# A change to a kernel

A Trainium2 kernel in Tile. Each change is traced through the code before it is run; then its result is given, and at the end why.

## The inputs

From the reference program:

~~~python
D_MODEL = 1024
BATCH = 1
SEQ = 1024
DEPTH = 1
DEC_BATCH = 8
DEC_SEQ = 1
PAST_LEN = 8192
PAGE_SIZE = 128
N_HEADS = 8
HEAD_DIM_K = 128
HEAD_DIM_V = 128
QK_DIM = N_HEADS * HEAD_DIM_K
V_DIM = N_HEADS * HEAD_DIM_V
QKV_DIM = 2 * QK_DIM + V_DIM
SHORT_CONV = 4
CHUNK = 64
CONF_DIM = D_MODEL // 2
CONF_CONV = 31
D_FF = 2816
FFN_CONV = 3
IN_COLS = QKV_DIM + V_DIM + 2 * N_HEADS + 2 * CONF_DIM + 2 * D_MODEL
NORM_EPS = 1e-6
kernel_name = "hybrid_gated_deltanet_conformer_convffn_step"
_first_inputs = setup_inputs
_narrow_inputs = setup_inputs
~~~

The reference program's inputs, by name, type and shape:

~~~text
x_prompt: float32 [1, 1024, 1024]
x_sample: float32 [8, 1, 1024]
state_delta: float32 [1, 8, 8, 128, 128]
state_qkv_conv: float32 [1, 8, 3, 3072]
state_conf_conv: float32 [1, 8, 30, 512]
state_ffn_conv: float32 [1, 8, 2, 5632]
norm_mix_w: float32 [1, 1024]
w_in: float32 [1, 1024, 7184]
conv_qkv_w: float32 [1, 4, 3072]
a_log: float32 [1, 8]
dt_bias: float32 [1, 8]
delta_norm_w: float32 [1, 128]
w_o_delta: float32 [1, 1024, 1024]
conf_conv_w: float32 [1, 31, 512]
conf_conv_b: float32 [1, 512]
conf_ln_w: float32 [1, 512]
conf_ln_b: float32 [1, 512]
w_o_conf: float32 [1, 512, 1024]
w_out: float32 [1, 1024, 1024]
norm_ffn_w: float32 [1, 1024]
w_up: float32 [1, 1024, 5632]
ffn_conv_w: float32 [1, 3, 5632]
ffn_conv_b: float32 [1, 5632]
w_down: float32 [1, 2816, 1024]
norm_final_w: float32 [1024]
~~~

## The kernel

This version passes the check below. Parts that the changes do not touch are left out, as marked.

~~~python
from contextlib import ExitStack
import numpy as np
import concourse.bass as bass
import concourse.tile as tile
from concourse import mybir
F32 = mybir.dt.float32
F32R = mybir.dt.float32r
I32 = mybir.dt.int32
AF = mybir.ActivationFunctionType
ALU = mybir.AluOpType
PSUM = bass.MemoryType.PSUM
DRAM = bass.MemoryType.DRAM
P = 128
D = 1024
KT = D // P
T = 1024
NB = 8
NT = T + NB
TH = 344
NTH = 3
NH = 8
NC = T // P
HB = 32
CONF = 512
CI = CONF // P
CW = 31
SC = 4
FF = 2816
NF = FF // P
FW = 3
EPS = 1e-6
MAGIC = 1597463007.0
# ... lines 33 to 37 left out
C_MEAN = C_X0 + 256
C_N = C_MEAN + 128
# ... lines 40 to 42 left out
C_ALL = C_SUF + 128
IN_SHAPES = dict(
# ... lines 45 to 47 left out
    const=(P, C_ALL), cqw=(P, NH, 3, SC), ccw=(P, CI, CW), ccv=(P, 3, CI), cfw=(P, 2 * NF, FW), cfb=(P, 2 * NF),
    nrm=(P, 3, KT), dnw=(P, 1), bab=(16, 1), alog=(1, NH),
# ... lines 50 to 55 left out
def body(tc, I, O):
    nc = tc.nc
    top = ExitStack()
    R = dict(reuse_waits="tile")
    def mul(out, a, b):
        nc.vector.tensor_tensor(out=out, in0=a, in1=b, op=ALU.mult)
    def add(out, a, b):
        nc.vector.tensor_tensor(out=out, in0=a, in1=b, op=ALU.add)
    def sub(out, a, b):
        nc.vector.tensor_tensor(out=out, in0=a, in1=b, op=ALU.subtract)
    def stt(out, a, s, b, op0, op1):
        nc.vector.scalar_tensor_tensor(out=out, in0=a, scalar=s, in1=b, op0=op0, op1=op1)
    def split(hi, lo, x):
        nc.scalar.copy(hi, x)
        sub(lo, x, hi.bitcast(F32))
    with top:
        top.enter_context(tc.manual_schedule(engines={mybir.EngineType.PE}))
        dram = top.enter_context(tc.tile_pool(name="dram", bufs=1, space=DRAM))
        cp = top.enter_context(tc.tile_pool(name="const", bufs=1, side="left", **R))
        wp = top.enter_context(tc.tile_pool(name="wp", bufs=2, side="left", **R))
        ap = top.enter_context(tc.tile_pool(name="act", bufs=1, side="left", **R))
        mmp = top.enter_context(tc.tile_pool(name="mmp", bufs=2, space=PSUM, **R))
        const = cp.tile([P, C_N], F32, name="const")
        ident = const[:, C_ID:C_ID + P]
        ones = cp.tile([P, P], F32, name="ones")
        nc.vector.memset(ones, 1.0)
        M1 = const[:, C_M1:C_M1 + P]
        M2 = const[:, C_M2:C_M2 + P]
        X0c = const[:, C_X0:C_X0 + 256]
        meanm = const[:, C_MEAN:C_MEAN + P]
        nrm = cp.tile([P, 3, KT], F32, name="nrm")
        th = [(t * TH, TH, TH if t < 2 else T - 2 * TH) for t in range(NTH)]
        def rsqrt(out, x, pool, shape, iters=3):
            t = pool.tile(shape, F32, tag="rs_t", name="rs_t")
            nc.vector.tensor_scalar(out=out.bitcast(I32), in0=x.bitcast(I32), scalar1=-0.5, scalar2=MAGIC,
                                    op0=ALU.mult, op1=ALU.add)
            for _ in range(iters):
# ... lines 93 to 113 stand in the diff
                wlist += [I["wga"][h - 1], I["wga"][h]]
            else:
                wlist += [I["wb"][h // 2], I["wa"][h // 2]]
            if h > 0:
                wlist.append(I["wz"][h - 1])
            wlist += [I["wk"][h], I["wq"][h], I["wv"][h]]
        wlist.append(I["wz"][NH - 1])
# ... lines 121 to 126 stand in the diff
            lo = pool.tile([P, kt, P], F32R, tag=ltag, name="wlo", bufs=bufs)
# ... lines 128 to 138 stand in the diff
                wstate["ready"].append(load_w(wlist[wstate["i"]], wp))
                wstate["i"] += 1
            return wstate["ready"].pop(0)
        bg = []
        def tick():
            for job in list(bg):
                if job["wait"] > 1:
                    job["wait"] -= 1
                    continue
                try:
                    job["wait"] = int(2 * (next(job["gen"]) or 1))
# ... lines 150 to 157 stand in the diff
            while not job["done"]:
                tick()
        def gemm(ps, w, rhs, kt, sel=None):
            wh, wl = w
            rh, rl = rhs
            parts = ((wh, rh), (wl, rh), (wh, rl))
# ... lines 164 to 170 stand in the diff
                                 stop=k == kt - 1 and i == 2)
                if n % 4 == 3:
                    tick()
        def mmtile():
            return mmp.tile([P, TH], F32, tag="mm", name="mm")
        cst = ExitStack()
        cf = cst.enter_context(tc.tile_pool(name="conf", bufs=1, side="left", **R))
        hhi = [ap.tile([P, KT, TH], F32R, tag=f"ahi{t}", name=f"hhi{t}") for t in range(NTH)]
# ... lines 179 to 197 stand in the diff
                nc.tensor.matmul(rb[:, o:o + n], r[0:n, j:j + 1].to_broadcast([n, P]), ident[0:n, 0:n],
                                 start=True, stop=True)
            return rb[:, 0:w]
        cqw = cp.tile([P, NH, 3, SC], F32, name="cqw")
        ccw = cp.tile([P, CI, CW], F32, name="ccw")
        ccv = cp.tile([P, 3, CI], F32, name="ccv")
        dnw = cp.tile([P, 1], F32, name="dnw")
        bab = cp.tile([16, 1], F32, name="bab")
        alog = cp.tile([P, NH], F32, name="alog")
        d_gc = dram.tile([2, NH * NC, P], F32, name="d_gc")
        d_dec = dram.tile([2, NB, NH], F32, name="d_dec")
        d_og = dram.tile([2, NH, P, T], F32, name="d_og")
        d_c = dram.tile([CI, P, T], F32, name="d_c")
        d_ga = dram.tile([KT, P, NT], F32, name="d_ga")
        d_gb = dram.tile([KT, P, NT], F32, name="d_gb")
        d_ch = dram.tile([2, CI, P, NT], F32, name="d_ch")
# ... lines 214 to 222 left out
        sgp = hs.enter_context(tc.tile_pool(name="sgp", bufs=4, side="right", **R))
        hstk = ExitStack()
        flags = dict()
        Xs = []
        hp = hstk.enter_context(tc.tile_pool(name="hp", bufs=1, side="right", **R))
        pst = hs.enter_context(tc.tile_pool(name="pst", bufs=3, space=PSUM, **R))
        psc = hs.enter_context(tc.tile_pool(name="psc", bufs=1, space=PSUM, **R))
        qpo = hp.tile([P, 24, SC - 1], F32, name="qpo")
        cpo = cf.tile([P, CI, CW - 1], F32, name="cpo")
        tt = hp.tile([P, NC, P], F32, name="tt")
# ... lines 233 to 239 stand in the diff
                ((hp, "zT", 2), (hp, "zT", 2), (hp, "pt", 2), (hp, "kt", 1))
# ... lines 241 to 329 stand in the diff
            cum = hp.tile([P, 3, P], F32, tag="kt", name="cum")
            nc.sync.dma_start(cum.rearrange("p a b -> p (a b)"), I["const"][:, C_TRI:C_ALL])
            tri, mid, suf = cum[:, 0], cum[:, 1], cum[:, 2]
            def carve(*sh):
                n = int(np.prod(sh))
# ... lines 335 to 337 left out
            btp = trp()
            btv = btp[:, 0:144].rearrange("p (c e) -> p c e", e=16)
            for c in range(NC):
                nc.tensor.transpose(btv[:, c, :], bas[:, c * P:(c + 1) * P], ident[0:16, 0:16])
            nc.tensor.transpose(btv[0:NB, NC, :], bas[:, T:NT], ident[0:16, 0:16])
            yield 2
            bt = carve(NC + 1, 16)
            nc.vector.memset(bt[:, NC, :], 0.0)
            nc.vector.tensor_copy(bt[:, 0:NC, :], btv[:, 0:NC, :])
            nc.vector.tensor_copy(bt[0:NB, NC, :], btv[0:NB, NC, :])
# ... lines 348 to 354 stand in the diff
            nc.scalar.activation(e, ab, AF.Exp, scale=-1.0)
            nc.vector.tensor_scalar(out=s, in0=e, scalar1=2.0, scalar2=None, op0=ALU.add)
            nc.vector.reciprocal(out=s2, in_=s)
            mul(s, e, s2)
            mul(s2, s, s)
            nc.vector.tensor_scalar(out=pl, in0=s2, scalar1=1.0 / 17, scalar2=None, op0=ALU.mult)
            for d in (15, 13, 11, 9, 7, 5, 3):
                stt(pl, pl, 1.0 / d, s2, ALU.add, ALU.mult)
            stt(pl, pl, 1.0, s, ALU.add, ALU.mult)
            nc.vector.tensor_scalar(out=e, in0=al, scalar1=0.0, scalar2=None, op0=ALU.max)
            stt(pl, pl, 2.0, e, ALU.mult, ALU.add)
            stt(g, pl, -1.0, ng.unsqueeze(1).to_broadcast(sh), ALU.mult, ALU.mult)
# ... lines 367 to 378 left out
            for i, src in enumerate((gcc, gam)):
                rp = trp()
                nc.tensor.transpose(rp[0:NG, 0:P], src.rearrange("p h c -> p (h c)"), ident)
                gr = carve(P)[0:NG]
# ... lines 383 to 392 left out
        def qkv_tile(h, j, dst, sq):
            w = cqw[:, h, j, :]
            raws = []
            def ev(t, ps, t0, n, npr):
                raw = hp.tile([P, SC - 1 + TH], F32, tag="raw", name="raw", bufs=2)
# ... lines 398 to 408 left out
                for i in (2, 1, 0):
                    stt(d, raw[:, i:i + npr], w[:, i:i + 1], d, ALU.mult, ALU.add)
                nc.scalar.activation(d, d, AF.Silu)
            tiles3([(next_w(), ev)])
        def z_tile(h, dst):
            def ev(t, ps, t0, n, npr):
                nc.scalar.activation(dst[:, t0:t0 + npr], ps[:, 0:npr], AF.Silu)
                if t == 2:
                    nc.scalar.activation(zdec[:, h, :], ps[:, npr:n], AF.Silu)
            tiles3([(next_w(), ev)])
        def glu_tiles(i):
            u = cf.tile([P, CW - 1 + T], F32, tag="u", name="u")
            stc = cf.tile([P, NB, CW], F32, tag="stc", name="stc")
# ... lines 422 to 438 stand in the diff
            nc.sync.dma_start(O["cs"][i], stc)
            acc = cf.tile([P, T], F32, tag="cacc", name="cacc")
            nc.scalar.activation(acc, u[:, CW - 1:CW - 1 + T], AF.Identity, bias=ccv[:, 0, i:i + 1],
                                 scale=ccw[:, i, CW - 1:CW])
            for j in range(CW - 1):
                for o in (0, 512):
                    stt(acc[:, o:o + 512], u[:, j + o:j + o + 512], ccw[:, i, j:j + 1], acc[:, o:o + 512], ALU.mult, ALU.add)
                    yield 1 + (j % 3 == 0)
            nc.sync.dma_start(d_c[i], acc)
            mul(stc, stc, ccw[:, i, :].unsqueeze(1).to_broadcast([P, NB, CW]))
            nc.vector.tensor_reduce(out=cdec[:, i, :], in_=stc, op=ALU.add, axis=mybir.AxisListType.X)
            nc.vector.tensor_scalar(out=cdec[:, i, :], in0=cdec[:, i, :], scalar1=ccv[:, 0, i:i + 1], scalar2=None,
                                    op0=ALU.add)
        CP = NT // 4
        def conf_norm():
            for q in range(4):
                t0 = q * CP
                c = cf.tile([P, CI, CP], F32, tag="u", name="c")
                scr = cf.tile([P, 3, CP], F32, tag="cacc", name="cscr")
                s, acc, sq = scr[:, 0], scr[:, 1], scr[:, 2]
                npr = min(CP, T - t0)
# ... lines 460 to 474 left out
                rb = yield from col_rsqrt_g(cf, trp, trp, acc, CP, 1.0 / CONF)
                for i in range(CI):
                    stt(c[:, i, :], c[:, i, :], ccv[:, 1, i:i + 1], rb, ALU.mult, ALU.mult)
                    nc.scalar.activation(c[:, i, :], c[:, i, :], AF.Silu, bias=ccv[:, 2, i:i + 1])
                    oh = cf.tile([P, CP], F32R, tag="stc" if i % 2 else "coh", name="chh")
                    ol = cf.tile([P, CP], F32R, tag="sb" if i % 2 else "col", name="cll")
                    split(oh, ol, c[:, i, :])
                    for x, v in enumerate((oh, ol)):
                        nc.sync.dma_start(d_ch[x, i, :, t0:t0 + CP], v.bitcast(F32))
                    yield
# ... lines 485 to 491 stand in the diff
            tiles3([(next_w(), gate_ev(dst))])
        cs = [slice(c * P, (c + 1) * P) for c in range(NC)]
        def sumsq(src, ss):
            for half in range(2):
                g = trp()
                gv = g.rearrange("p (c i) -> p c i", i=P)
                for i in range(4):
                    nc.tensor.transpose(gv[:, i, :], src[:, cs[half * 4 + i]], ident)
# ... lines 500 to 504 left out
        def delta_a(X):
            h, kT = X["h"], X["kT"]
# ... lines 507 to 512 left out
            sc = hp.tile([P, 4, NC], F32, tag="sc", name="sc", bufs=2)
            brk, c1, nc1g, rqs = [sc[:, i, :] for i in range(4)]
# ... lines 515 to 519 left out
            while h > 0 and "qdone" not in Xs[h - 1]:
# ... lines 521 to 523 left out
            gr = hp.tile([P, NC, P], F32, tag="gr", name="gr")
            nc.sync.dma_start(gr.rearrange("p c i -> p (c i)"),
                              d_gc[0, h * NC:(h + 1) * NC].rearrange("c i -> (c i)").unsqueeze(0).broadcast_to([P, T]))
            yield 2
            while h > 0 and "dt" not in Xs[h - 1]:
                yield
            am = hp.tile([P, NC, P], F32, tag="am", name="am")
# ... lines 531 to 540 stand in the diff
                gv = g.rearrange("p (c i) -> p c i", i=P)
                for i in range(4):
                    c = half * 4 + i
                    nc.tensor.matmul(gv[:, i, :], kT[:, cs[c]], kT[:, cs[c]], start=True, stop=True)
                for i in range(4):
                    c = half * 4 + i
                    stt(am[:, c, :], gv[:, i, :], c1[:, c:c + 1], am[:, c, :], ALU.mult, ALU.mult)
                yield
            for b in range(4):
                nc.sync.dma_start(d_a[b].rearrange("c i j -> i c j"),
                                  am[HB * b:HB * (b + 1), :, HB * b:HB * (b + 1)])
# ... lines 552 to 572 left out
                nc.sync.dma_start(dt[HB * b:HB * (b + 1)].rearrange("p c r -> p (c r)"),
                                  d_x[:, b].rearrange("i c r -> i (c r)"))
            yield 14 if h == NH - 1 else 22 if h == 0 else 18
            X.update(dt=dt, d_x=d_x)
        def delta_q(X):
# ... lines 578 to 592 stand in the diff
            yield 3
            for half in range(2):
                g = trp()
                gv = g.rearrange("p (c i) -> p c i", i=P)
                for i in range(4):
                    c = half * 4 + i
                    nc.tensor.matmul(gv[:, i, :], kT[:, cs[c]], qT[:, cs[c]], start=True, stop=True)
                mul(pt[:, 4 * half:4 * half + 4, :], gv, pt[:, 4 * half:4 * half + 4, :])
                yield
            ss = hp.tile([P, NC], F32, tag="ss", name="ss")
            yield from sumsq(qT, ss)
            nc.vector.tensor_scalar(out=ss, in0=ss, scalar1=EPS, scalar2=None, op0=ALU.add)
# ... lines 605 to 611 stand in the diff
                yield
            am, pt = X["am"], X["pt"]
            brk, c1, nc1g, rqs = X["sc"]
            kt = hp.tile([P, NC, P], F32, tag="kt", name="kt")
            vs = hp.tile([P, NC, P], F32, tag="vs", name="vs")
            for src, dst, scl in ((vT, vs, brk), (kT, kt, eg[:, h, :])):
                for half in range(2):
                    g = trp()
                    gv = g.rearrange("p (c i) -> p c i", i=P)
                    for i in range(4):
                        nc.tensor.transpose(gv[:, i, :], src[:, cs[half * 4 + i]], ident)
# ... lines 623 to 635 left out
            zs = hp.tile([P, NC, HB], F32, tag="zs", name="zs")
            xs = hp.tile([P, NC, HB], F32, tag="xs", name="xs")
            ev, odd = (slice(0, 32), slice(64, 96)), (slice(32, 64), slice(96, 128))
# ... lines 639 to 663 left out
            t1 = hp.tile([64, NC, 64], F32, tag="zs", name="t1")
            z2 = hp.tile([64, NC, 64], F32, tag="xs", name="z2")
# ... lines 666 to 682 left out
            for c in range(NC):
                if c > 0:
                    pk = psc.tile([P, P], F32, tag="ch", name="pk")
# ... lines 686 to 714 left out
        def delta_c(X):
# ... lines 716 to 719 left out
            x = hp.tile([P, NC], F32, tag="fx", name="fx")
# ... lines 721 to 733 left out
            for qr in range(4):
# ... lines 735 to 739 left out
                og = oo[:, 2 * qr:2 * qr + 2, :].rearrange("p c i -> p (c i)")
# ... lines 741 to 807 left out
        def decode_end():
            X = Xs[NH - 1]
# ... lines 810 to 814 left out
            ps3 = trp()
# ... lines 816 to 824 left out
        def og_load():
            slots = (("Sb", "vb"), ("zT", "kT"), ("qT", "pt"), ("gr", "ab"), ("am", "vT"), ("kt", "vs"), ("tt", "kT"),
                     ("qT", "pt"))
            X, W = Xs[NH - 1], Xs[NH - 2]
            ready = (lambda: "dec" in X, lambda: "done" in W and "zT" in X, lambda: "chained" in W,
                     lambda: "qdone" in X and "dt" in X, lambda: "merged" in X) + (lambda: "chained" in X,) * 3
            for h in range(NH):
                while not ready[h]():
                    yield
                for i, og in enumerate((oghi, oglo)):
                    g = slots[h][i]
                    og[h] = hp.tile([P, NT], F32R, tag=g, name="og", bufs=2 if g in ("zT", "kT", "qT", "pt") else 1)
                    if h < NH - 1:
                        nc.gpsimd.dma_start(og[h][:, 0:T].bitcast(F32), d_og[i, h])
            while "ogd" not in flags:
                yield
            for h in range(NH):
                split(oghi[h][:, T:NT], oglo[h][:, T:NT], ogd[:, h, :])
            flags["og"] = True
        jb = []
        def chain_b():
            for h in range(NH):
                while len(Xs) <= h:
                    yield
                yield from delta_b(Xs[h])
# ... lines 850 to 862 stand in the diff
            if h % 2:
                gate(d_ga[h - 1])
                gate(d_ga[h])
            else:
                if conv:
                    finish(conv)
                u, stc = glu_tiles(h // 2)
                conv = spawn(conf_conv(h // 2, u, stc))
            if h == 0:
                spawn(chain_b())
            if h > 0:
                wait_x(h - 3, "done")
# ... lines 875 to 880 left out
            kT = hp.tile([P, T], F32, tag="kT", name="kT", bufs=2)
            qkv_tile(h, 1, kT, sq_)
            X = dict(h=h, kT=kT)
            ja = spawn(delta_a(X))
            qT = hp.tile([P, T], F32, tag="qT", name="qT", bufs=2)
# ... lines 886 to 896 left out
        wait_x(NH - 3, "done")
# ... lines 898 to 902 left out
        def conf_tail():
            while not conv["done"]:
                yield
            yield from conf_norm()
        cj = spawn(conf_tail())
        for m in range(KT):
            gate(d_gb[m])
        while not ("og" in flags and "done" in Xs[NH - 1]):
            tick()
        mhi = [ap.tile([P, KT, TH], F32R, tag=f"ahi{t}", name=f"mhi{t}") for t in range(NTH)]
        mlo = [ap.tile([P, KT, TH], F32R, tag=f"alo{t}", name=f"mlo{t}") for t in range(NTH)]
        c0st = ExitStack()
        chi, clo = [None] * NTH, [None] * NTH
        def load_c0():
            pool = c0st.enter_context(tc.tile_pool(name="c0", bufs=1, side="left", **R))
            for i, (v, nm) in enumerate(((chi, "chi"), (clo, "clo"))):
                ct = pool.tile([P, CI, TH], F32R, name=nm)
                nc.gpsimd.dma_start(ct.bitcast(F32), d_ch[i, :, :, 0:TH].rearrange("i p t -> p i t"))
                v[0] = [ct[:, k, :] for k in range(CI)]
        def load_c(t):
            for i, (v, og) in enumerate(((chi, oghi), (clo, oglo))):
                v[t] = [og[k][:, 0:TH] for k in range(CI * (t - 1), CI * t)]
                for k in range(CI):
                    (nc.sync if t == 1 else nc.sync).dma_start(v[t][k].bitcast(F32), d_ch[i, k, :, t * TH:(t + 1) * TH])
        for m in range(KT):
            w = next_w()
            for t, (t0, n, npr) in enumerate(th):
                sa = sgp.tile([P, TH], F32, tag="sg", name="sga")
# ... lines 931 to 937 stand in the diff
                    load_c(2)
            if m == KT - 2:
                finish(cj)
                cst.close()
                load_c0()
        sas = (("raw", 2), ("zs", 1), ("raw", 2), ("xs", 1))
        for m in range(KT):
            w = next_w()
            for t, (t0, n, npr) in enumerate(th):
                sg = sgp.tile([P, TH], F32, tag="sg", name="sgb")
                nc.sync.dma_start(sg, d_gb[m, :, t0:t0 + TH])
                g, bufs = sas[(NTH * m + t) % 4]
                sa = hp.tile([P, TH], F32, tag=g, name="sa", bufs=bufs)
# ... lines 951 to 959 stand in the diff
        fst = ExitStack()
        rp_ = fst.enter_context(tc.tile_pool(name="res", bufs=1, side="right", **R))
        x1 = [rp_.tile([P, KT, TH], F32, name=f"x1_{t}") for t in range(NTH)]
        nsp = fst.enter_context(tc.tile_pool(name="nsp", bufs=1, side="right", **R))
        mm2 = fst.enter_context(tc.tile_pool(name="mm2", bufs=4, space=PSUM, **R))
        psn2 = fst.enter_context(tc.tile_pool(name="psn2", bufs=1, space=PSUM, **R))
        alt = dict(i=0)
# ... lines 967 to 974 left out
        def sq_acc(t, src, m, key):
# ... lines 976 to 978 left out
            else:
                sq = nsp.tile([P, TH], F32, tag="nsq", name="nsq", bufs=2)
# ... lines 981 to 983 left out
        op_ = ost.enter_context(tc.tile_pool(name="op", bufs=2, side="right", **R))
        wo = [None] * KT
        h2hi, h2lo = [None] * NTH, [None] * NTH
        def norm2(t):
            yield 3
            rb = yield from col_rsqrt_g(nsp, psc_, psb_, nacc[t], TH, 1.0 / D)
# ... lines 990 to 999 left out
        for t, (t0, n, npr) in enumerate(th):
            for m in range(KT):
                if t == 0 and m + 1 < KT:
                    load_wo(m + 1)
                xs = op_.tile([P, TH], F32, tag="xs", name="xs")
# ... lines 1005 to 1028 left out
        def up_mm(i, raw, acc):
            nc.gpsimd.memset(raw[:, 0:FW - 1], 0.0)
            def ev(t, ps, t0, n, npr):
                nc.scalar.copy(raw[:, FW - 1 + t0:FW - 1 + t0 + npr], ps[:, 0:npr])
                nc.scalar.activation(acc[:, t0:t0 + npr], ps[:, 0:npr], AF.Identity, bias=cfb[:, i:i + 1],
                                     scale=cfw[:, i, 2:3])
# ... lines 1035 to 1037 left out
        def up_taps(i, raw, acc, lo=0, hi=T):
# ... lines 1039 to 1082 left out
        def up_last(f):
# ... lines 1084 to 1086 left out
            def act(t):
                lo, hi, end = t * TH, min((t + 1) * TH, T), (t + 1) * TH
# ... lines 1089 to 1093 left out
            for t in range(NTH):
# ... lines 1095 to 1098 left out
                if t == 0:
                    wh = ap.tile([P, 2, KT, P], F32R, tag="ahi0", name="wdh")
                    wl = ap.tile([P, 2, KT, P], F32R, tag="alo0", name="wdl")
                    for i in range(2):
                        wd[f - 1 + i] = split_w(I["wdn"][f - 1 + i], wh[:, i], wl[:, i])
                elif t == 1:
                    yh[f] = ap.tile([P, NT], F32R, tag="ahi1", name="yh")
                    yl[f] = ap.tile([P, NT], F32R, tag="alo1", name="yl")
                    act(0)
                    act(1)
                else:
                    act(2)
        def get_wd(g):
            for f in range(G * g, G * g + G):
                wd[f] = load_w(I["wdn"][f], fp_, "wdh", "wdl", 2)
        def down_mt(fs, m, t):
            t0 = t * TH
            ps = mmtile2()
            n, last = 0, 3 * len(fs) - 1
            for f in fs:
                whm, wlm = wd[f][0][:, m, :], wd[f][1][:, m, :]
                for w, y in ((whm, yh), (whm, yl), (wlm, yh)):
                    nc.tensor.matmul(ps, w, y[f][:, t0:t0 + TH], start=n == 0, stop=n == last)
                    n += 1
            add(x1[t][:, m, :], x1[t][:, m, :], ps)
        NGR = NF // G
        for g in range(NGR - 1):
            up_pair(G * g)
            up_pair(G * g + 1)
            if g > 0:
                for m in range(KT):
                    for t in range(NTH):
                        down_mt((G * g - 2, G * g - 1), m, t)
            get_wd(g)
        up_pair(NF - 2)
        up_last(NF - 1)
        nc.sync.dma_start(O["fp"], fpo)
        nc.sync.dma_start(O["fs"], stf)
        def final(t):
            t0, n, _ = th[t]
            yield 1
            rb = yield from col_rsqrt_g(nsp, psc_, psb_, nacc[t], TH, 1.0 / D, 2)
# ... lines 1141 to 1146 stand in the diff
                down_mt(range(NF - 4, NF), m, t)
                sq_acc(t, x1[t][:, m, :], m, "nf")
            fj = spawn(final(t))
        finish(fj)
        fst.close()
def _const():
    c = np.zeros((P, C_ALL), np.float32)
    i = np.arange(P)
    c[:, C_ID:C_ID + P] = np.eye(P)
# ... lines 1156 to 1158 left out
    x0 = np.zeros((P, HB, 8), np.float32)
    for p in range(P):
        for s in range(8):
            x0[p, 4 * s + p // HB, s] = 1.0
# ... lines 1163 to 1168 left out
def _layout(a):
# ... lines 1170 to 1183 left out
    d = dict(
# ... lines 1185 to 1189 left out
        const=_const(),
# ... lines 1191 to 1193 left out
        nrm=np.stack([chan(a["norm_mix_w"][0]), chan(a["norm_ffn_w"][0]), chan(a["norm_final_w"])], 1),
        dnw=a["delta_norm_w"][0][:, None],
        bab=np.concatenate([np.zeros(8, np.float32), a["dt_bias"][0]])[:, None], alog=a["a_log"],
# ... lines 1197 to 1205 left out
def _unlayout(r):
# ... lines 1207 to 1216 left out
    qs = r["qs"].transpose(1, 2, 0, 3, 4).reshape(P, 24, NB, SC)
# ... lines 1218 to 1227 left out
def kernel(**inputs):
# ... lines 1229 to 1232 left out
    ins = {k: nc.dram_tensor("in_" + k, a.shape, F32, kind="ExternalInput").ap() for k, a in arrays.items()}
# ... lines 1234 to 1238 left out
~~~

## The check

Each version is built for the chip and then run in the instruction-level simulator with its race detector on. The run must end, and the outputs must be finite and agree with the reference within bounds. A version can fail by a data race, a semaphore race, a deadlock, NaN or inf, wrong values, a read of memory that it has not written, or a refusal by the build. The simulator fills memory that was never written with NaN and refuses most reads of bytes that still belong to an earlier tile. Tile gives a tile its slot at its first write; tiles of one tag take their slots in the order in which the code first writes them, while other ready work may be reordered; a deadlock over slots is found when the kernel is built.

## Change 1, to the kernel above

~~~diff
--- before.py
+++ after.py
@@ -93,21 +93,6 @@
                 mul(t, out, out)
                 stt(t, t, -0.5, x, ALU.mult, ALU.mult)
                 stt(out, t, 1.5, out, ALU.add, ALU.mult)
-        def wide_rsqrt(ps, scale, r, x, t):
-            halves = (slice(0, TH // 2), slice(TH // 2, TH))
-            for v in halves:
-                nc.vector.tensor_scalar(out=x[:, v], in0=ps[:, v], scalar1=scale, scalar2=EPS, op0=ALU.mult,
-                                        op1=ALU.add)
-            for v in halves:
-                nc.vector.tensor_scalar(out=r[:, v].bitcast(I32), in0=x[:, v].bitcast(I32), scalar1=-0.5,
-                                        scalar2=MAGIC, op0=ALU.mult, op1=ALU.add)
-            for _ in range(3):
-                for v in halves:
-                    mul(t[:, v], r[:, v], r[:, v])
-                for v in halves:
-                    stt(t[:, v], t[:, v], -0.5, x[:, v], ALU.mult, ALU.mult)
-                for v in halves:
-                    stt(r[:, v], t[:, v], 1.5, r[:, v], ALU.add, ALU.mult)
         wlist = [I["wba"]]
         for h in range(NH):
             if h % 2:
@@ -121,6 +106,7 @@
         for src in ("wgb", "wod", "woc"):
             wlist += [I[src][m] for m in range(KT)]
         wstate = dict(i=0, ready=[], n=len(wlist))
+        weng = dict(e=nc.gpsimd)
         def load_w(src, pool, htag="whi", ltag="wlo", bufs=3):
             kt = src.shape[1]
             hi = pool.tile([P, kt, P], F32R, tag=htag, name="whi", bufs=bufs)
@@ -128,11 +114,11 @@
             return split_w(src, hi, lo)
         def split_w(src, hi, lo):
             kt = src.shape[1]
-            with ExitStack():
-                for k in range(0, kt, 4):
-                    raw = wp.tile([P, 4, P], F32, tag="wraw", name="wraw")
-                    nc.sync.dma_start(raw, src[:, k:k + 4, :])
-                    split(hi[:, k:k + 4], lo[:, k:k + 4], raw)
+            for k in range(0, kt, 4):
+                raw = wp.tile([P, 4, P], F32, tag="wraw", name="wraw")
+                nc.sync.dma_start(raw, src[:, k:k + 4, :])
+                nc.scalar.copy(hi[:, k:k + 4], raw)
+                weng["e"].tensor_tensor(out=lo[:, k:k + 4], in0=raw, in1=hi[:, k:k + 4].bitcast(F32), op=ALU.subtract)
             return hi, lo
         def next_w():
             while wstate["i"] < wstate["n"] and len(wstate["ready"]) < 3:
@@ -150,8 +136,8 @@
                 except StopIteration:
                     job["done"] = True
                     bg.remove(job)
-        def spawn(gen):
-            job = dict(gen=gen, wait=1, done=False)
+        def spawn(gen, wait=1):
+            job = dict(gen=gen, wait=wait, done=False)
             bg.append(job)
             return job
         def finish(job):
@@ -164,7 +150,7 @@
             if sel is None:
                 seq = [(k, i) for k in range(kt) for i in range(3)]
             else:
-                seq = [(k, i) for i in sel for k in range(kt)]
+                seq = [(k, i) for k in range(kt) for i in sel]
             for n, (k, i) in enumerate(seq):
                 lhs, r = parts[i]
                 nc.tensor.matmul(ps, lhs[:, k, :], r(k), start=k == 0 and i == 0,
@@ -179,19 +165,23 @@
         hlo = [ap.tile([P, KT, TH], F32R, tag=f"alo{t}", name=f"hlo{t}") for t in range(NTH)]
         def hrhs(t):
             return (lambda k: hhi[t][:, k, :]), (lambda k: hlo[t][:, k, :])
-        def col_rsqrt_g(pool, ps1, ps2, acc, w, scale, wait=4):
+        def col_rsqrt_g(pool, ps1, ps2, acc, w, scale, wait=4, urgent=False):
             nj = -(-w // P)
             cols = [(j, j * P, min(P, w - j * P)) for j in range(nj)]
             ps = ps1()
-            r = pool.tile([P, nj], F32, tag="nrm_r", name="nrm_r")
-            x = pool.tile([P, nj], F32, tag="nrm_x", name="nrm_x")
+            r = pool.tile([P, nj], F32, tag="nrm_r", name="nrm_r", bufs=2)
+            x = pool.tile([P, nj], F32, tag="nrm_x", name="nrm_x", bufs=2)
             nc.vector.memset(x, 1.0)
+            parts = acc if isinstance(acc, list) else [acc]
             for j, o, n in cols:
-                nc.tensor.matmul(ps[0:n, j:j + 1], acc[:, o:o + n], ones[:, 0:1], start=True, stop=True)
-            for j, o, n in cols:
-                nc.vector.tensor_scalar(out=x[0:n, j:j + 1], in0=ps[0:n, j:j + 1], scalar1=scale, scalar2=EPS,
-                                        op0=ALU.mult, op1=ALU.add)
-            rsqrt(r, x, pool, [P, nj])
+                for i, a in enumerate(parts):
+                    nc.tensor.matmul(ps[0:n, j:j + 1], a[:, o:o + n], ones[:, 0:1], start=i == 0,
+                                     stop=i == len(parts) - 1)
+            with tc.high_priority() if urgent else ExitStack():
+                for j, o, n in cols:
+                    nc.vector.tensor_scalar(out=x[0:n, j:j + 1], in0=ps[0:n, j:j + 1], scalar1=scale, scalar2=EPS,
+                                            op0=ALU.mult, op1=ALU.add)
+                rsqrt(r, x, pool, [P, nj])
             yield wait
             rb = ps2()
             for j, o, n in cols:
@@ -233,7 +223,7 @@
         nc.gpsimd.memset(tt, 0.0)
         def trp():
             return pst.tile([P, 512], F32, tag="tr", name="tr")
-        def load_x(t):
+        def load_x(t, between={}):
             t0 = t * TH
             slots = ((hp, "vs", 1), (hp, "am", 1), (hp, "vb", 1), (hp, "oo", 1)), \
                 ((hp, "vT", 1), (hp, "ab", 1), (hp, "gr", 1), (hp, "Sb", 1)), \
@@ -241,89 +231,140 @@
             xs_ = [p.tile([P, 2, TH], F32, tag=g, name="xt", bufs=b) for p, g, b in slots[t]]
             for k in range(0, KT, 2):
                 nc.sync.dma_start(xs_[k // 2], I["xT"][k:k + 2, :, t0:t0 + TH].rearrange("k p t -> p k t"))
+                if k in between:
+                    between[k]()
             return [xs_[k // 2][:, k % 2, :] for k in range(KT)]
-        def apply1(t, xk, rb):
+        def apply1(t, xk, rb, pk=()):
             for k in range(KT):
                 stt(xk[k], xk[k], nrm[:, 0, k:k + 1], rb, ALU.mult, ALU.mult)
                 nc.scalar.copy(hhi[t][:, k, :], xk[k])
             for k in range(KT):
-                sub(hlo[t][:, k, :], xk[k], hhi[t][:, k, :].bitcast(F32))
-        def sq_sum(xk):
-            acc = hp.tile([P, TH], F32, tag="kT", name="acc", bufs=2)
+                ins = (nc.gpsimd if k in pk else nc.vector).tensor_tensor(
+                    out=hlo[t][:, k, :], in0=xk[k], in1=hhi[t][:, k, :].bitcast(F32), op=ALU.subtract)
+            return ins
+        last = {}
+        def norm1(t, xk, acc, wait):
+            if wait:
+                yield wait
+            rb = yield from col_rsqrt_g(hp, trp, trp, acc, TH, 1.0 / D, 4, True)
+            last[t] = apply1(t, xk, rb, () if t == 1 else (2, 4, 6))
+        w0, w1, w2 = [[wp.tile([P, KT, P], F32R, tag=g, name=g, bufs=3) for g in ("whi", "wlo")] for _ in range(3)]
+        raw0 = [wp.tile([P, 4, P], F32, tag="wraw", name="wraw") for _ in range(2)]
+        raw1 = cf.tile([P, KT, P], F32, tag="cacc", name="raw1")
+        raw2 = hp.tile([P, KT, P], F32, tag="kT", name="raw2", bufs=2)
+        acc1, acc2 = [hp.tile([P, 2, TH], F32, tag="kT", name="accs", bufs=2)[:, i, :] for i in range(2)]
+        acc0 = hp.tile([P, TH], F32, tag="xs", name="acc0")
+        sqt = [hp.tile([P, TH], F32, tag="raw", name="sq", bufs=2) for _ in range(2)]
+        qs = [hp.tile([P, 2, TH], F32, tag="qT", name="sq", bufs=2) for _ in range(2)]
+        sqt += [qs[0][:, 0, :], qs[0][:, 1, :], qs[1][:, 0, :]]
+        acc1b = qs[1][:, 1, :]
+        def raw_load(i):
+            return lambda: nc.sync.dma_start(raw0[i], wlist[0][:, 4 * i:4 * i + 4, :])
+        def sq_add(acc, x, first, eng=nc.gpsimd):
+            if first:
+                nc.scalar.activation(acc, x, AF.Square)
+                return
+            sq = sqt.pop(0)
+            sqt.append(sq)
+            nc.scalar.activation(sq, x, AF.Square)
+            eng.tensor_tensor(out=acc, in0=acc, in1=sq, op=ALU.add)
+        def split_h(w, raw, i):
+            split(w[0][:, 4 * i:4 * i + 4], w[1][:, 4 * i:4 * i + 4], raw)
+        with tc.manual_schedule(engines={mybir.EngineType.DVE, mybir.EngineType.Activation}):
+            dmy = hp.tile([P, 1], F32, tag="fx", name="dmy")
+            nc.scalar.activation(dmy, ones[:, 0:1], AF.Silu)
+            nc.scalar.dma_start(nrm, I["nrm"])
+            x0 = load_x(0, {0: raw_load(0), 4: raw_load(1)})
+            nc.sync.dma_start(raw1, wlist[1])
+            x1_ = load_x(1)
+            nc.sync.dma_start(raw2, wlist[2])
+            nc.sync.dma_start(const, I["const"][:, 0:C_N])
+            x2_ = load_x(2)
             for k in range(KT):
-                if k == 0:
-                    nc.scalar.activation(acc, xk[k], AF.Square)
-                else:
-                    sq = hp.tile([P, TH], F32, tag="qT", name="sq", bufs=2)
-                    nc.scalar.activation(sq, xk[k], AF.Square)
-                    nc.gpsimd.tensor_tensor(out=acc, in0=acc, in1=sq, op=ALU.add)
-            return acc
-        def norm1(t, xk, acc, wait):
-            yield wait
-            rb = yield from col_rsqrt_g(hp, trp, trp, acc, TH, 1.0 / D)
-            apply1(t, xk, rb)
-        with tc.manual_schedule(engines={mybir.EngineType.DVE, mybir.EngineType.Activation}):
-            x0 = load_x(0)
-            raw0 = [wp.tile([P, 4, P], F32, tag="wraw", name="wraw") for _ in range(2)]
+                nc.scalar.activation(hhi[0][:, k, :], x0[k], AF.Copy, scale=nrm[:, 0, k:k + 1])
+                stt(hlo[0][:, k, :], x0[k], nrm[:, 0, k:k + 1], hhi[0][:, k, :].bitcast(F32), ALU.mult, ALU.subtract)
+                if k in (1, 5):
+                    split_h(w0, raw0[k // 4], k // 4)
+                if k % 2:
+                    sq_add(acc0, x0[k - 1], k == 1)
+                    sq_add(acc0, x0[k], False)
             for i in range(2):
-                nc.sync.dma_start(raw0[i], wlist[0][:, 4 * i:4 * i + 4, :])
-            nc.sync.dma_start(nrm, I["nrm"])
-            nc.sync.dma_start(const, I["const"][:, 0:C_N])
-            x1_, x2_ = load_x(1), load_x(2)
-            sp0 = trp()[:, 0:TH]
-            for k in range(0, KT, 2):
-                s0 = hp.tile([P, TH], F32, tag="qT", name="s0", bufs=2)
-                s1 = hp.tile([P, TH], F32, tag="raw", name="s1", bufs=2)
-                nc.scalar.activation(s0, x0[k], AF.Square)
-                mul(s1, x0[k + 1], x0[k + 1])
-                add(s0, s0, s1)
-                nc.tensor.matmul(sp0, ones, s0, start=k == 0, stop=k == KT - 2)
-            w0 = [wp.tile([P, KT, P], F32R, tag=g, name=g, bufs=3) for g in ("whi", "wlo")]
+                split_h(w1, raw1[:, 4 * i:4 * i + 4], i)
+            for k in range(4):
+                sq_add(acc1, x1_[k], k == 0)
+                sq_add(acc1b, x1_[4 + k], k == 0, nc.vector)
             for i in range(2):
-                split(w0[0][:, 4 * i:4 * i + 4], w0[1][:, 4 * i:4 * i + 4], raw0[i])
-            wstate["ready"].append(w0)
-            wstate["i"] = 1
-            acc1 = sq_sum(x1_)
-            rb0 = hp.tile([P, TH], F32, tag="zs", name="rb0")
-            wide_rsqrt(sp0, 1.0 / D, rb0, hp.tile([P, TH], F32, tag="xs", name="rs0"),
-                       hp.tile([P, TH], F32, tag="raw", name="rs0", bufs=2))
-            for k in range(KT):
-                stt(x0[k], x0[k], nrm[:, 0, k:k + 1], rb0, ALU.mult, ALU.mult)
-                nc.scalar.copy(hhi[0][:, k, :], x0[k])
-            wstate["ready"].append(load_w(wlist[1], wp))
-            wstate["i"] = 2
-            for k in range(KT):
-                sub(hlo[0][:, k, :], x0[k], hhi[0][:, k, :].bitcast(F32))
-            acc2 = sq_sum(x2_)
+                nc.scalar.copy(w2[0][:, 4 * i:4 * i + 4], raw2[:, 4 * i:4 * i + 4])
+                nc.gpsimd.tensor_tensor(out=w2[1][:, 4 * i:4 * i + 4], in0=raw2[:, 4 * i:4 * i + 4],
+                                        in1=w2[0][:, 4 * i:4 * i + 4].bitcast(F32), op=ALU.subtract)
+            wstate["ready"] += [w0, w1, w2]
+            wstate["i"] = 3
         for tl, nm in ((bab, "bab"), (cqw, "cqw"), (ccw, "ccw"), (ccv, "ccv"), (dnw, "dnw")):
-            nc.gpsimd.dma_start(tl, I[nm])
-        nc.gpsimd.dma_start(alog, I["alog"].broadcast_to([P, NH]))
-        nj = [spawn(norm1(1, x1_, acc1, 1)), spawn(norm1(2, x2_, acc2, 8))]
+            nc.sync.dma_start(tl, I[nm])
+        nc.sync.dma_start(alog, I["alog"].broadcast_to([P, NH]))
         NG = NH * NC
         bcol = hp.tile([P, NH, NC], F32, name="bcol")
         gcc = hp.tile([P, NH, NC], F32, name="gcc")
         gam = hp.tile([P, NH, NC], F32, name="gam")
         eg = hp.tile([P, NH, NC], F32, name="eg")
         gl = hp.tile([P, NH, NC], F32, name="gl")
-        def tiles3(todo, hook=None):
+        def tiles3(todo):
             for t in range(NTH):
-                if hook:
-                    hook(t)
-                for i, (w, ev) in enumerate(todo):
-                    if w is None:
-                        todo[i] = (next_w(), ev)
-                        w = todo[i][0]
-                    if hook and t == 0 and i < 2:
-                        ps = (mmtile(), ps) if i else mmtile()
-                        gemm(ps[0] if i else ps, w, hrhs(t), KT, (0, 1))
-                        if i:
-                            for j in range(2):
-                                gemm(ps[1 - j], todo[j][0], hrhs(t), KT, (2,))
-                                todo[j][1](t, ps[1 - j], *th[t])
-                        continue
+                for w, ev in todo:
                     ps = mmtile()
                     gemm(ps, w, hrhs(t), KT)
                     ev(t, ps, *th[t])
+        def first_tiles(evs):
+            rb0 = hp.tile([P, TH], F32, tag="zs", name="rb0")
+            ws = []
+            nj = {}
+            def norm0():
+                rb = yield from col_rsqrt_g(hp, trp, trp, acc0, TH, 1.0 / D, 4, True)
+                nc.scalar.copy(rb0, rb)
+            def renorm0():
+                yield 6
+                with tc.issue_after(last[2].ins):
+                    apply1(0, x0, rb0, (2, 4, 6))
+            for t in range(NTH):
+                if t:
+                    finish(nj[t])
+                ps = []
+                for i in range(2):
+                    if t == 0:
+                        ws.append(next_w())
+                    ps.append(mmtile())
+                    gemm(ps[i], ws[i], hrhs(t), KT, (0, 1))
+                if t == 0:
+                    n0 = norm0()
+                    next(n0)
+                for i in range(2):
+                    gemm(ps[i], ws[i], hrhs(t), KT, (2,))
+                if t:
+                    for i in range(2):
+                        evs[i](t, ps[i], *th[t])
+                    ps3 = mmtile()
+                else:
+                    for k in range(KT):
+                        sq_add(acc2, x2_[k], k == 0)
+                    n1 = norm1(1, x1_, [acc1, acc1b], 0)
+                    next(n1)
+                    nj[1] = spawn(n1, 5)
+                    ws.append(next_w())
+                    ps3 = trp()[:, 0:TH]
+                if t == 0:
+                    for _ in n0:
+                        pass
+                    for i in range(2):
+                        evs[i](t, ps[i], *th[t], rb0)
+                gemm(ps3, ws[2], hrhs(t), KT)
+                if t == 0:
+                    nj[2] = spawn(norm1(2, x2_, acc2, 2))
+                evs[2](t, ps3, *th[t], rb0 if t == 0 else None)
+                if t == 1:
+                    finish(nj[2])
+                    nj[0] = spawn(renorm0())
+            finish(nj[0])
+            weng["e"] = nc.vector
         def beta_alpha(bas):
             scr = hp.tile([P, T], F32, tag="vs", name="scr")
             used = dict(n=0)
@@ -348,7 +389,8 @@
             sh = [P, NC + 1, NH]
             be, ab, e, s, s2, pl, g = [carve(NC + 1, NH) for _ in range(7)]
             ng = carve(NH)
-            nc.scalar.activation(be, bt[:, :, 0:NH], AF.Sigmoid)
+            nc.scalar.activation(be, bt[:, :, 0:NH], AF.Tanh, scale=0.5)
+            nc.vector.tensor_scalar(out=be, in0=be, scalar1=0.5, scalar2=0.5, op0=ALU.mult, op1=ALU.add)
             al = bt[:, :, NH:16]
             nc.scalar.activation(ng, alog, AF.Exp)
             stt(ab, al, -1.0, al, ALU.mult, ALU.max)
@@ -422,17 +464,26 @@
             nc.sync.dma_start(stc, I["sconf"][i])
             nc.gpsimd.memset(u[:, 0:CW - 1], 0.0)
             sbs = {}
-            def ev_b(t, ps, t0, n, npr):
+            def ev_b(t, ps, t0, n, npr, rb=None):
                 sbs[t] = cf.tile([P, TH], F32, tag="sb", name="sb")
-                nc.scalar.activation(sbs[t], ps, AF.Sigmoid)
-            def ev_a(t, ps, t0, n, npr):
+                if rb is not None:
+                    mul(sbs[t], ps, rb)
+                    ps = sbs[t]
+                nc.scalar.activation(sbs[t], ps, AF.Tanh, scale=0.5)
+                if rb is None:
+                    nc.gpsimd.tensor_scalar(out=sbs[t], in0=sbs[t], scalar1=0.5, scalar2=0.5, op0=ALU.mult, op1=ALU.add)
+            def ev_a(t, ps, t0, n, npr, rb=None):
+                if rb is not None:
+                    stt(sbs[t], sbs[t], 1.0, rb, ALU.add, ALU.mult)
+                    stt(u[:, CW - 1 + t0:CW - 1 + t0 + npr], ps[:, 0:npr], 0.5, sbs[t][:, 0:npr], ALU.mult, ALU.mult)
+                    return
                 mul(u[:, CW - 1 + t0:CW - 1 + t0 + npr], ps[:, 0:npr], sbs[t][:, 0:npr])
                 if t == 2:
                     mul(stc[:, :, CW - 1], ps[:, npr:n], sbs[t][:, npr:n])
             if i:
                 tiles3([(next_w(), ev_b), (next_w(), ev_a)])
             else:
-                tiles3([(None, ev_ba), (None, ev_b), (None, ev_a)], norm_hook)
+                first_tiles((ev_ba, ev_b, ev_a))
             nc.gpsimd.tensor_copy(cpo[:, i, :], u[:, T:T + CW - 1])
             return u, stc
         def conf_conv(i, u, stc):
@@ -485,7 +536,7 @@
         def gate_ev(dst):
             def ev(t, ps, t0, n, npr):
                 sg = sgp.tile([P, TH], F32, tag="sg", name="sg")
-                nc.scalar.activation(sg, ps, AF.Sigmoid)
+                nc.scalar.activation(sg, ps, AF.Tanh, scale=0.5)
                 nc.scalar.dma_start(dst[:, t0:t0 + n], sg)
             return ev
         def gate(dst):
@@ -531,10 +582,17 @@
             for c in range(NC):
                 stt(am[:, c, :], gr[:, c, :], gcc[:, h, c:c + 1], M1, ALU.subtract, ALU.max)
                 if c % 2:
-                    yield
-            for v in (am[:, 0:4], am[:, 4:8]):
-                nc.scalar.activation(v, v, AF.Exp, scale=-1.0)
-            X.update(gr=gr, am=am, sc=(brk, c1, nc1g, rqs))
+                    yield 0.5
+            pt = hp.tile([P, NC, P], F32, tag="pt", name="pt", bufs=2)
+            for c in range(NC):
+                stt(pt[:, c, :], gr[:, c, :], gcc[:, h, c:c + 1], M2, ALU.subtract, ALU.min)
+                if c % 2:
+                    yield 0.5
+            amf, ptf = (d.rearrange("p c i -> p (c i)") for d in (am, pt))
+            first = nc.scalar.activation(amf, amf, AF.Exp, scale=-1.0)
+            with tc.issue_after(first.ins):
+                nc.scalar.activation(ptf, ptf, AF.Exp)
+            X.update(gr=gr, am=am, pt=pt, sc=(brk, c1, nc1g, rqs))
             yield 4
             for half in range(2):
                 g = trp()
@@ -578,15 +636,8 @@
             h, kT, qT = X["h"], X["kT"], X["qT"]
             while "gr" not in X:
                 yield
-            gr = X["gr"]
+            pt = X["pt"]
             brk, c1, nc1g, rqs = X["sc"]
-            pt = hp.tile([P, NC, P], F32, tag="pt", name="pt", bufs=2)
-            for c in range(NC):
-                stt(pt[:, c, :], gr[:, c, :], gcc[:, h, c:c + 1], M2, ALU.subtract, ALU.min)
-                if c % 2:
-                    yield
-            for v in (pt[:, 0:4], pt[:, 4:8]):
-                nc.scalar.activation(v, v, AF.Exp)
             gr2 = hp.tile([P, NC, P], F32, tag="gr", name="gr2")
             nc.sync.dma_start(gr2.rearrange("p c i -> p (c i)"),
                               d_gc[1, h * NC:(h + 1) * NC].rearrange("c i -> (c i)").unsqueeze(0).broadcast_to([P, T]))
@@ -605,7 +656,7 @@
             rsqrt(rqs, ss, hp, [P, NC])
             nc.vector.tensor_scalar(out=rqs, in0=rqs, scalar1=QS, scalar2=None, op0=ALU.mult)
             mul(qT, qT, gr2.rearrange("p c i -> p (c i)"))
-            X.update(pt=pt, qdone=True)
+            X.update(qdone=True)
         def delta_b(X):
             h, kT, qT, vT = X["h"], X["kT"], X["qT"], X["vT"]
             while "qdone" not in X:
@@ -850,13 +901,14 @@
         def wait_x(h, key):
             while h >= 0 and key not in Xs[h]:
                 tick()
-        def norm_hook(t):
-            if t > 0:
-                finish(nj[t - 1])
         conv = None
         bas = hp.tile([16, NT], F32, tag="pt", name="bas", bufs=2)
-        def ev_ba(t, ps, t0, n, npr):
-            nc.scalar.activation(bas[:, t0:t0 + n], ps[0:16, :], AF.Identity, bias=bab)
+        def ev_ba(t, ps, t0, n, npr, rb=None):
+            d, src = bas[:, t0:t0 + n], ps[0:16, :]
+            if rb is not None:
+                mul(d, src, rb[0:16])
+                src = d
+            nc.scalar.activation(d, src, AF.Identity, bias=bab)
             if t == NTH - 1:
                 jb.append(spawn(beta_alpha(bas)))
         for h in range(NH):
@@ -931,7 +983,7 @@
                 nc.sync.dma_start(sa, d_ga[m, :, t0:t0 + n])
                 ps = mmtile()
                 gemm(ps, w, ((lambda k: oghi[k][:, t0:t0 + TH]), (lambda k: oglo[k][:, t0:t0 + TH])), KT)
-                mul(sa, ps, sa)
+                stt(sa, sa, 1.0, ps, ALU.add, ALU.mult)
                 nc.gpsimd.dma_start(d_ga[m, :, t0:t0 + n], sa)
                 if m == KT - 1 and t == 0:
                     load_c(1)
@@ -951,9 +1003,10 @@
                 nc.sync.dma_start(sa, d_ga[m, :, t0:t0 + TH])
                 ps = mmtile()
                 gemm(ps, w, ((lambda k: chi[t][k]), (lambda k: clo[t][k])), CI)
-                mul(sg, ps, sg)
+                stt(sg, sg, 1.0, ps, ALU.add, ALU.mult)
                 add(sg, sg, sa)
-                split(mhi[t][:, m, :], mlo[t][:, m, :], sg)
+                nc.scalar.activation(mhi[t][:, m, :], sg, AF.Copy, scale=0.5)
+                stt(mlo[t][:, m, :], sg, 0.5, mhi[t][:, m, :].bitcast(F32), ALU.mult, ALU.subtract)
         hstk.close()
         c0st.close()
         hs.close()
@@ -1141,6 +1194,8 @@
             for m in range(KT):
                 stt(x1[t][:, m, :], x1[t][:, m, :], nrm[:, 2, m:m + 1], rb, ALU.mult, ALU.mult)
                 nc.sync.dma_start(O["y"][m, :, t0:t0 + n], x1[t][:, m, :])
+                if t < 2 and m % 1 == 0:
+                    yield 1
         for t, (t0, n, npr) in enumerate(th):
             for m in range(KT):
                 tick()
~~~

### Trace

**Step 1. The hunks in order.**
- `wide_rsqrt` is removed.
- `split_w` does its subtraction on `weng["e"]`, GpSimd at first.
- `spawn` takes a `wait`.
- `gemm` with `sel` walks k first.
- `col_rsqrt_g` takes a list of accumulators and `urgent`; tags `nrm_r` and `nrm_x` get `bufs=2`.
- `load_x` gets `between`; `apply1` gets `pk` and returns its last instruction.
- The prologue is rewritten: tags kT, xs, raw, qT, cacc, whi, wlo, wraw, fx.
- `first_tiles` replaces `norm_hook`: tags mm, tr, zs.
- Sigmoid becomes Tanh in beta, glu and gates, with factors repaired downstream.
- `pt` moves from `delta_q` to `delta_a`.
- `ev_ba` takes `rb`.
- The mix splits use a 0.5 scale.
- `final` gains a `yield 1` inside its store loop for t < 2.

**Step 2. Split gemm and PSUM flags.** In `first_tiles`, `gemm(ps[i], ws[i], hrhs(t), KT, (0, 1))` starts at k=0, i=0 and never stops; the `(2,)` call never starts and stops at k=7, i=2. ps[0] and ps[1] are two `mm` tiles in different banks, so neither start clears the other's written-bits. `ps3` is a `tr` tile at t=0 and a third `mm` tile later, after `evs[0]` and `evs[1]` are issued. The groups hold.

**Step 3. Are there enough `tr` slots at t=0?** First writes come in the order n0's `ps`, n1's `ps`, n0's `rb`, `ps3`, n1's `rb`, over three slots. `ps3` needs n0's `ps` released; its readers are the `tensor_scalar` lines, which depend on nothing later on PE. n1 is spawned with wait 5, so it resumes at the fifth tick of the 24-matmul `ps3` gemm, when n1's own `ps` has its readers and n0's `rb` has its copy into `rb0`. No cycle appears.

**Step 4. Prologue tags.** kT has two slots and three tiles: `raw2`, the tile of acc1, the tile of acc2. acc2 is first written in `first_tiles`, after `raw2`'s last reader, the w2 subtraction. `raw1` in `cacc` is 8·128·4 = 4096 bytes, equal to the later `[P, T]` tile. w0, w1 and w2 fill the three whi slots; `next_w` loads wlist[3] at its second call, and its copy has to outlast w0's use at t=2, which depends on nothing in wlist[3]. The five square buffers rotate with tracked reuse. Nothing is read before its writer.

**Step 5. Arithmetic with the deferred norm.** `hhi[0]` and `hlo[0]` split x·nrm without rb, so every t=0 product needs rb. `ev_ba` multiplies by `rb[0:16]`; `ev_b` multiplies before Tanh; `ev_a` forms (tanh+1)·rb, then ps·0.5·that. That is ps·rb·sigmoid. For t>0 the GpSimd line makes 0.5·tanh+0.5 in SBUF, which GpSimd may touch. The gates keep tanh; `stt(sa, sa, 1.0, ps, ALU.add, ALU.mult)` and its sg twin give twice the product, and both final split lines carry 0.5. These agree.

**Step 6. Is x0 still intact when `renorm0` reads it?** `renorm0` is spawned after t=1. Its first tick yields 6, so wait becomes 12. At t=2 the four partial gemms give 4+4+2+2 = 12 ticks, leaving wait at 1. `beta_alpha` is spawned by `evs[0]` at that point. Tick 13 serves the list in order: `renorm0` first, issuing all of `apply1(0, ...)`, then `beta_alpha`, which creates `scr` in tag vs. So `scr` comes after x0's last access in code order, and `finish(nj[0])` closes the rest. `last[2]` is set because `finish(nj[2])` precedes the spawn, and its k=7 instruction is on the vector engine.

**Step 7. `pt` in `delta_a`.** `pt` is written from `gr` and `gcc` before `X.update(gr=gr, am=am, pt=pt, ...)`; `delta_q` waits for "gr" and then takes `X["pt"]`. `yield 0.5` gives int(1.0) = 1, a valid wait. The `gr2` tile in tag gr comes after `pt`'s reads in code order. Some waits in `delta_a` are left out, so the two-slot rotation across heads cannot be fully closed here; no printed line breaks it.

**Step 8. Does every `final` job finish?** The new lines are `if t < 2 and m % 1 == 0:` and `yield 1`. m % 1 is 0 for every m, so the job stops after each of the eight stores. `tick` turns `yield 1` into wait 2: one tick decrements, the next one runs.

Count from the spawn of `final(t)`, whose `col_rsqrt_g` call passes wait 2:
- tick 1: `yield 1`, wait 2;
- tick 2: decrement;
- tick 3: the column sums, yield 2, wait 4;
- ticks 4 to 6: decrements;
- tick 7: the rest of `col_rsqrt_g`, then the m=0 scaling and store, yield.

After that m runs at tick 7+2m: m=4 at tick 15, m=5 at 17, m=7 at 21.

**Step 9. How many ticks does each job get?** The closing loop calls `tick()` once per m, 8 per t. `down_mt`, printed whole, has a plain matmul loop and no tick. `fj = spawn(final(t))` overwrites `fj`, and only the last is awaited: `finish(fj)`, then `fst.close()`.

- `final(2)` has no inner yield, so at its tick 7 it issues all stores and ends. `finish(fj)` therefore makes 7 ticks.
- `final(0)` gets 8 + 8 + 7 = 23 ticks. m=7 is stored at tick 21; it completes.
- `final(1)` gets 8 + 7 = 15 ticks. At tick 15 it issues m=4. Ticks 17, 19 and 21 never occur.

Could another line drive it on? After `finish(fj)` the printed text is `fst.close()` and then the next function. Closing the pools does not advance a generator. Most of `sq_acc` and `mmtile2` is left out, and no printed line shows a tick there. Before the change, `final(1)` needed only 7 of its 15 ticks.

So the instructions for m=5, 6, 7 at t=1 are never created. `O["y"][m, :, t0:t0 + n]` with t0=344, n=344 stays unwritten for those m, which is 384 channels over 344 tokens.

**Step 10. What does the run then show?** No instruction waits on the missing stores and no later instruction reads those bytes, so there is no hang, race or refused read. The output region in DRAM keeps the simulator's fill, NaN, and the finiteness test meets it. If the output buffers began with finite contents the symptom would instead be wrong values, but the stated rule is NaN.

**Step 11. Weighing.** The prologue, Tanh rewrite and `pt` move close as far as printed. The tick shortage in `final(1)` is fixed by Python counts when the kernel is built, the same on every schedule, so it ranks first. The forecast is NaN in output y, channels 640 to 1023, tokens 344 to 687. The remaining doubt lies in the unseen body of `sq_acc`.

Verdict before the run: it produces NaN or inf (chance of passing: 5 in 100).

### Result

The version produced NaN or inf.

~~~text
output 0 (1, 1024, 1024): relative error nan (under 2e-2 is asked for); farthest at (0, 344, 640): nan for -26.781999588012695; 132096 of 1048576 elements are not finite
output 1 (8, 1, 1024): relative error 2.203e-06 (under 2e-2 is asked for); farthest at (3, 0, 290): 24.651325225830078 for 24.650894165039062
output 2 (1, 1, 8, 128, 128): relative error 6.918e-06 (under 2e-2 is asked for); farthest at (0, 0, 4, 125, 29): 2.6690311431884766 for 2.6690943241119385
output 3 (1, 1, 3, 3072): relative error 3.241e-07 (under 2e-2 is asked for); farthest at (0, 0, 0, 1346): -3.744964361190796 for -3.7449707984924316
output 4 (1, 1, 30, 512): relative error 4.064e-07 (under 2e-2 is asked for); farthest at (0, 0, 16, 280): 8.653730392456055 for 8.65372371673584
output 5 (1, 1, 2, 5632): relative error 1.329e-06 (under 2e-2 is asked for); farthest at (0, 0, 0, 3522): 37.22393798828125 for 37.224098205566406
output 6 (1, 8, 8, 128, 128): relative error 8.805e-07 (under 2e-2 is asked for); farthest at (0, 4, 5, 50, 44): 5.060434341430664 for 5.060427188873291
output 7 (1, 8, 3, 3072): relative error 4.053e-07 (under 2e-2 is asked for); farthest at (0, 0, 2, 3061): 11.191972732543945 for 11.191986083984375
output 8 (1, 8, 30, 512): relative error 3.370e-07 (under 2e-2 is asked for); farthest at (0, 3, 29, 89): -4.745669841766357 for -4.745660781860352
output 9 (1, 8, 2, 5632): relative error 1.476e-06 (under 2e-2 is asked for); farthest at (0, 3, 1, 3118): -39.15745544433594 for -39.15769577026367
~~~

## Trying a fix

Step 9 found it. Output 0's first bad element (0, 344, 640) is t=1, m=5, and 132096 = 384 · 344 matches the three missing stores of `final(1)`. Every `final` job must be awaited; `finish(fj)` awaits only the last. The added `yield 1` can stay.

~~~diff
--- before.py
+++ after.py
@@ -1202,6 +1202,7 @@
                 down_mt(range(NF - 4, NF), m, t)
                 sq_acc(t, x1[t][:, m, :], m, "nf")
-            fj = spawn(final(t))
-        finish(fj)
+            fj = [spawn(final(t))] if t == 0 else fj + [spawn(final(t))]
+        for job in fj:
+            finish(job)
         fst.close()
 def _const():
~~~

Awaiting the whole list gives `final(1)` 21 ticks, so m=5 to 7 are stored before `fst.close()`. Its `rb` now stays in use after `final(2)` makes its own, but `final(0)` and `final(1)` already overlapped that way and that version was built and ran. The late vector lines need nothing later from PE, so a slot deadlock is unlikely. The other nine outputs already agree; the remaining doubt is the left-out pool sizes. Chance of passing: 93 in 100.

The patched version passed the check.

The patched version passed, so the missing stores were the fault; it was not run on a chip. The patch cures it: every `final` job is awaited, and both the `yield 1` and its placement are kept. In code order the last three stores of `final(1)` now follow those of `final(2)`. The slot doubt over left-out pool sizes in the forecast is settled, since the build found no deadlock. The 21 ticks named with the patch are those up to the m=7 store: the job yields once more after it and ends at tick 23, so awaiting it gives `final(1)` 23 ticks.

## Why change 1 failed

A generator in `bg` emits instructions only when `tick` resumes it, so each spawned job must be resumed until its last instruction is issued before the program closes. `fj = spawn(final(t))` overwrites the handle, and `finish(fj)` serves the others only as long as the last job lives. In the kernel before the change, `final` had no yield between its stores, so seven ticks were enough.

A chip would be harmed too: the program contains no instruction that writes that part of y, so it would hold whatever the buffer held before. What that would be is not run.

The trace in hindsight. Steps 8 and 9 decided it, and their tick counts hold. Step 9 rested on the left-out bodies of `sq_acc` and `mmtile2` adding no tick; the count of missing elements leaves room for at most one tick beyond the 15 counted for `final(1)`, since m=5 would have been stored at tick 17. Step 7 rested on unseen waits in `delta_a`. The patched version passes with the Tanh rewrite, deferred norm and moved `pt` in place, so no second fault showed in the check; no run tested those hunks alone.

To carry over. When a yield is added inside a background generator, a wait in it is lengthened or a tick is taken away, count the ticks each spawned job gets before the program ends, and check that every job, not only the last one held in the variable, is driven past its last instruction.
